# A change to a kernel

A Trainium2 kernel in Tile. Each change is traced through the code before it is run; then its result is given, and at the end why.

## The inputs

From the reference program:

~~~python
D_MODEL = 1024
BATCH = 1
SEQ = 512
DEPTH = 1
CHUNK = 64
Q_BLOCK = 128
ROPE_THETA = 500000.0
EPS = 1e-6
NEG = -1e30
MLA_HEADS = 8
MLA_Q_LORA = 384
MLA_KV_LORA = 256
MLA_NOPE = 64
MLA_ROPE = 32
MLA_V = 64
DSA_HEADS = 8
DSA_HEAD_DIM = 64
DSA_ROT = DSA_HEAD_DIM // 4
IDX_HEADS = 8
IDX_DIM = 64
IDX_ROT = IDX_DIM // 4
DSA_TOPK_MAX = 256
N_GROUPS = 8
EXPERTS_PER_GROUP = 4
N_EXPERTS = N_GROUPS * EXPERTS_PER_GROUP
EXPERT_FF = 256
TOPK_IN_GROUP = 2
IN_SIZES = (
    MLA_Q_LORA,
    MLA_KV_LORA,
    MLA_ROPE,
    DSA_HEADS * DSA_HEAD_DIM,
    DSA_HEADS * DSA_HEAD_DIM,
    DSA_HEADS * DSA_HEAD_DIM,
    IDX_HEADS * IDX_DIM,
    IDX_DIM,
    IDX_HEADS,
    D_MODEL,
    D_MODEL,
)
IN_WIDTH = sum(IN_SIZES)
N_META = 16
CONV_WIDTH = D_MODEL
CONV_KERNEL = 31
RWKV_HEAD = 64
RWKV_HEADS = D_MODEL // RWKV_HEAD
RWKV_WIDTH = RWKV_HEADS * RWKV_HEAD
DECAY_LORA = 64
ICLR_LORA = 64
GATE_LORA = 160
D_FF = 2816
FFN_KERNEL = 3
ALPHA = (2.0 * DEPTH) ** 0.25
def setup_inputs(seed=0):
    out = dict(first_inputs(seed))
    for name, value in second_inputs(seed + 1).items():
        if name != "x":
            out[name + "_2"] = value
    return out
def setup_inputs(seed=0):
    import zlib
    import numpy as np
    out = dict(_drawn_inputs(seed))
    spreads = {}
    factors = {'mla_q_norm_g': 2.944, 'b_router_group': 2.857, 'b_router_expert': 3.609}
    for name, (base, spread) in spreads.items():
        noise = np.random.default_rng([zlib.crc32(name.encode()), seed]).standard_normal(out[name].shape)
        drawn = base * np.exp(spread * noise) if base else spread * noise
        out[name] = __import__('jax').numpy.asarray(drawn.astype(out[name].dtype))
    for name, factor in factors.items():
        out[name] = (out[name] * factor).astype(out[name].dtype)
    return out
~~~

## The kernel

This version passes the check below. Parts that the changes do not touch are left out, as marked.

~~~python
import math
from contextlib import ExitStack
import numpy as np
import concourse.bass as bass
import concourse.tile as tile
from concourse import mybir
from concourse.bass import ds
from concourse._compat import with_exitstack
F32 = mybir.dt.float32
F32R = mybir.dt.float32r
I32 = mybir.dt.int32
AF = mybir.ActivationFunctionType
OP = mybir.AluOpType
# ... lines 14 to 19 left out
D = 1024
# ... lines 21 to 79 left out
def tile_blocks(ctx: ExitStack, tc: tile.TileContext, a, out, dbg=None):
    nc = tc.nc
    V, A, G, TE, SY = nc.vector, nc.scalar, nc.gpsimd, nc.tensor, nc.sync
    X = mybir.AxisListType.X
# ... lines 84 to 86 left out
    sm = front.enter_context(tc.tile_pool(name="small", bufs=1))
    block1 = ExitStack()
    ua, ut, u1 = (block1.enter_context(tc.tile_pool(name=n_, bufs=1, reuse_waits="tile"))
# ... lines 90 to 95 left out
    NU = {"H": 16, "E": 9, "C": 10, "M": 10, "D": 6, "O": 4, "P": 5, "B": 4, "J": 2, "T": 5, "R": 38, "L": 6, "W": 2}
    PS = {"mm": 2, "tp": 1, "sps": 2, "pt": 2, "po": 1}
    def U(tag, name, dt=F32, n=512):
        if tag == "H":
            return up.tile([128, 532], dt, name=name, tag=tag, bufs=NU[tag])
        p = {"T": ut, "M": ua, "D": ua, "O": ua, "P": ua}.get(tag, u1)
        return p.tile([128, 512], dt, name=name, tag=tag, bufs=NU[tag])[:, :n]
    def ps(tag, name="ps", n=512):
        return (pm if tag in ("mm", "cb") else pb if tag in ("xg", "ms") else pp).tile([128, 512], F32, name=name, tag=tag, bufs=PS[tag])[:, :n]
# ... lines 105 to 116 left out
    def C(name, rows=128):
        g, o, w = _COFF[name]
        return csts[g][:rows, o:o + w]
    load_consts(0)
    ident = C("ident")
# ... lines 122 to 134 left out
        V.tensor_tensor(l, r, h, op=OP.subtract)
# ... lines 136 to 143 left out
    def wtile1(src, kt, n):
        hs, ls = [], []
# ... lines 146 to 159 left out
        TE.matmul(o, lh, rh, start=start, stop=False)
        TE.matmul(o, lh, rl, start=False, stop=False)
        TE.matmul(o, ll, rh, start=False, stop=stop)
    def rsqrt(x, n, mul, eps):
        p = x.shape[0]
        s = sm.tile([128, 18], F32, name="rsA", bufs=2)[:p, :n]
        y = sm.tile([128, 18], F32, name="rsY", bufs=4)[:p, :n]
        t = sm.tile([128, 18], F32, name="rsT", bufs=2)[:p, :n]
        V.tensor_scalar(s, x, mul, eps, op0=OP.mult, op1=OP.add)
        V.tensor_scalar(y.bitcast(I32), s.bitcast(I32), -0.5, float(0x5f3759df), op0=OP.mult, op1=OP.add)
        for i in range(3):
            V.tensor_tensor(t, y, y, op=OP.mult)
            V.scalar_tensor_tensor(t, t, -0.5, s, op0=OP.mult, op1=OP.mult)
            V.scalar_tensor_tensor(y, t, 1.5, y, op0=OP.add, op1=OP.mult)
        return y
# ... lines 175 to 177 left out
        A.activation(y, x, AF.Sqrt, scale=mul, bias=epst[eps][:p])
# ... lines 179 to 204 left out
    (gmix, gq, gkv, gff), _ = vectors("vec1", [[(a["norm_mix_g"][0], 8), (a["mla_q_norm_g"][0], 3),
                                               (a["mla_kv_norm_g"][0], 2), (a["norm_ffn_g"][0], 8)]])
# ... lines 207 to 221 left out
            p = ps("pt")
# ... lines 223 to 249 left out
        V.tensor_tensor(t[0], x1, co, op=OP.mult)
        V.tensor_tensor(t[1], x_2, si, op=OP.mult)
        V.tensor_tensor(t[2], x_2, co, op=OP.mult)
        V.tensor_tensor(t[3], x1, si, op=OP.mult)
# ... lines 254 to 256 left out
    for i in range(3):
        if i < 2:
            wh, wl = load_w(w_in, 256 * i, 256) if i else w0
        else:
            kv = kview(w_in)
            def src(k0, k1, dst):
                SY.dma_start(dst[:, :, :184], kv[:, k0:k1, 488:672])
                SY.dma_start(dst[:, :, 184:], kv[:, k0:k1, 2720:2792])
            wh, wl = wtile1(src, 8, 256)
        def body(bp, p, i=i):
# ... lines 267 to 270 left out
    ssc = sm.tile([128, 16], F32, name="ssc")
# ... lines 272 to 278 left out
    ssq = sm.tile([128, 8], F32, name="ssq")
# ... lines 280 to 283 left out
    kpe = sm.tile([128, 4, 32], F32, name="kpe")
    wi = sm.tile([128, 4, 8], F32, name="wi")
    kiT = U("E", "kiT")
    p = ps("tp")
    for bp in range(2):
# ... lines 289 to 292 left out
        k2 = U("T", "ki2", n=256).rearrange("p (b s j) -> p b s j", b=2, s=2)
# ... lines 294 to 296 left out
        for s in range(2):
            b = 2 * bp + s
            TE.transpose(p[:, b * 128:(b + 1) * 128], k2[:, s].rearrange("p s j -> p (s j)"), ident)
    evac(kiT, p)
    for bp in range(2):
        for s in range(2):
            b = 2 * bp + s
            for ci, c0, c1, r_ in ((0, 0, 256, rq), (1, 0, 128, rq), (1, 128, 256, rk), (2, 24, 152, rk)):
                v_ = CN[ci, bp][:, s, c0:c1]
                V.tensor_scalar(v_, v_, r_[:, b:b + 1], None, op0=OP.mult)
    cq, ck = [], []
    for lst, gv, f, ci, c0 in ((cq, gq, 0, 0, 0), (cq, gq, 1, 0, 128), (cq, gq, 2, 1, 0),
                               (ck, gkv, 0, 1, 128), (ck, gkv, 1, 2, 24)):
        p = ps("tp")
        for b in range(4):
            TE.transpose(p[:, b * 128:(b + 1) * 128], CN[ci, b // 2][:, b % 2, c0:c0 + 128], ident)
        h_, l_ = U("C", "ch", F32R), U("C", "cl", F32R)
        split_t(h_, l_, p, gv[:, f:f + 1])
        lst.append((h_, l_))
    def heads_fm(c0, tag, name):
        wh, wl = load_w(w_in, c0, 256)
        tms = []
        def body(bp, p):
            d = U("T", "tm").rearrange("p (s c) -> p s c", s=2)
# ... lines 321 to 323 left out
            tms.append(d)
        proj_tm(wh, wl, body)
        res = []
        for f in range(2):
            q = ps("tp")
            for b in range(4):
                TE.transpose(q[:, b * 128:(b + 1) * 128], tms[b // 2][:, b % 2, f * 128:(f + 1) * 128], ident)
            t = U(tag, name)
            evac(t, q)
            res.append(t)
# ... lines 334 to 336 left out
    for bi in (1, 2, 3):
        nk = 128 * (bi + 1)
        sc, wk = (ua.tile([128, nk], F32, name=f"{n_}{bi}") for n_ in ("sc", "wk"))
        for h in range(8):
            if h % 2 == 0:
                pq = [ps("sps", n=nk) for _ in range(2)]
# ... lines 343 to 355 left out
        with tc.high_priority(offset=-PTK):
            for r in range(16):
                m8 = sm.tile([128, 8], F32, name="m8", bufs=2)
                V.max(m8, sc if r == 0 else wk)
                V.match_replace(wk, m8, sc if r == 0 else wk, LOW)
            V.tensor_tensor(wk, wk, sc, op=OP.is_equal)
            V.tensor_scalar(wk, wk, NEG, None, op0=OP.mult)
        sel[bi] = wk
    sel[0] = C("zmask")[:, 384:]
    def attention(bi, qf, kf, v, mask, scale, o_sb):
        nk = 128 * (bi + 1)
        po = ps("po")
        for f in range(2):
            ptbs, ss = [], [ps("sps", n=nk) for _ in range(2)]
# ... lines 370 to 372 left out
            for j in (2 * f, 2 * f + 1):
                s = ss[j % 2]
                st = sm.tile([128, 4], F32, name="st", bufs=5)
# ... lines 376 to 380 left out
                pt = ps("pt", n=nk)
                for kb in range(bi + 1):
                    TE.transpose(pt[:, kb * 128:(kb + 1) * 128], pr[:, kb * 128:(kb + 1) * 128], ident)
                ptb = U("B", "ptb", n=nk)
                evac(ptb, pt)
                ptbs.append(ptb)
# ... lines 387 to 393 left out
    wrt = u1.tile([128, 8, 40], F32, name="wrt")
    SY.dma_start(wrt[:, :, 0:8], kview(a["w_router_group"][0]))
    SY.dma_start(wrt[:, :, 8:40], kview(a["w_router_expert"][0]))
    brt = sm.tile([128, 40], F32, name="brt")
    for c0, nn, src in ((0, 8, a["b_router_group"][0]), (8, 32, a["b_router_expert"][0])):
        SY.dma_start(brt[:, c0:c0 + nn], bass.AP(tensor=src.tensor, offset=src.offset, ap=[[0, 128], [1, nn]]))
    cdr = a["conv_dw_2"][0].rearrange("j c -> (j c)")
    (ln_g, ln_b, mus, w0h, a0h, k_k, k_a, r_k, lxg, lxb, cdb, clg, clb, bgh, l1g, l1b, _, _), vec2 = vectors("vec2", [
# ... lines 402 to 409 left out
        V.tensor_scalar(v_, v_, 0.5, None, op0=OP.mult)
    mu1, k_ah, k_a1 = (cp.tile([128, n_], F32, name=f"vec3{i}") for i, n_ in enumerate((27, 8, 8)))
    V.tensor_scalar(mu1, mus, -1.0, 1.0, op0=OP.mult, op1=OP.add)
    V.tensor_scalar(k_ah, k_a, 0.5, None, op0=OP.mult)
# ... lines 414 to 416 left out
    zm = C("zmask")
    w_uq, w_uk, w_uv = a["w_uq"][0], a["w_uk"][0], a["w_uv"][0]
    def mla_proj(i):
        wh, wl = load_w(w_uq, 384 * i, 384, kt=3)
        qT, kT, va, tq = [], [], [], []
        for b in range(4):
            p = ps("mm", n=384)
# ... lines 424 to 426 left out
            t = U("T", "tq", n=384)
# ... lines 428 to 431 left out
            tq.append(t)
        for h in range(4):
            p = ps("tp")
            for b in range(4):
                TE.transpose(p[:96, b * 128:(b + 1) * 128], tq[b][:, h * 96:(h + 1) * 96], ident)
            t = U("M", "qaT")
            evac(t[:96], p[:96])
            qT.append(t)
        cs = slice(256 * i, 256 * i + 256)
        def src(k0, k1, dst):
            SY.dma_start(dst[:, :2], kview(w_uk)[:, :, cs])
            SY.dma_start(dst[:, 2:], kview(w_uv)[:, :, cs])
        wh, wl = wtile1(src, 4, 256)
        tk = []
        for bp in range(2):
            pk, pv = ps("mm"), ps("mm")
# ... lines 448 to 454 left out
            for s in range(2):
                b = 2 * bp + s
                t = U("T", "tk", n=384)
# ... lines 458 to 460 left out
                tk.append(t)
            t = U("M", "va")
            evac(t, pv)
            va.append(t)
        for h in range(4):
            p = ps("tp")
            for b in range(4):
                TE.transpose(p[:96, b * 128:(b + 1) * 128], tk[b][:, h * 96:(h + 1) * 96], ident)
            t = U("M", "kaT")
            evac(t[:96], p[:96])
            kT.append(t)
        return qT, kT, va
    def split_o(ts, tag):
        res = []
        for t in ts:
            h_, l_ = U(tag, "osh", F32R), U(tag, "osl", F32R)
            halve(t, h_, l_)
            res.append((h_, l_))
        return res
    def mla_attn(qkv):
        qT, kT, va = qkv
        o_sb = [U("O", "oa") for _ in range(2)]
        with tc.high_priority(offset=PAT):
# ... lines 484 to 487 left out
            return split_o(o_sb, "C")
    def dsa_proj(i):
# ... lines 490 to 493 left out
        def body(bp, p):
            t = U("D", "vb")
            evac(t.rearrange("p (s c) -> p s c", s=2), p)
            vb.append(t)
        proj_tm(wh, wl, body)
        return qT, kT, vb
    def dsa_attn(qkv):
        qT, kT, vb = qkv
        o_sb = [U("O", "ob") for _ in range(2)]
        with tc.high_priority(offset=PAT):
# ... lines 504 to 509 left out
    def gates(off, c, tag):
        wh, wl = load_w(w_in, off + 256 * c, 256)
        res = []
        for m in range(2):
            ms = slice(m * 128, (m + 1) * 128)
            pg = ps("mm")
            for k in range(8):
                mm3(pg, wh[k][:, ms], wl[k][:, ms], HH[k], HL[k], k == 0, k == 7)
            t = U(tag, "sg")
            A.activation(t, pg, AF.Sigmoid)
            res.append(t)
        return res
    def oproj(w, c2, osp, body):
        wh, wl = load_w(w, 512 * c2, 512, kt=4)
        for m in range(4):
            ms = slice(m * 128, (m + 1) * 128)
            py = ps("mm")
            for k in range(4):
                mm3(py, wh[k][:, ms], wl[k][:, ms], osp[k][0], osp[k][1], k == 0, k == 3)
# ... lines 529 to 540 left out
        V.tensor_tensor(YA[f], py, YA[f], op=OP.mult)
# ... lines 542 to 545 left out
    for c2 in range(2):
        gb = gates(3816, 2 * c2, "T") + gates(3816, 2 * c2 + 1, "T")
        def body(f, py):
# ... lines 549 to 551 left out
            h_, l_ = U("C", "yh", F32R), U("E", "yl", F32R)
            split_t(h_, l_, t)
            Y.append((h_, l_))
        oproj(a["w_o_b"][0], c2, osb, body)
    x2 = {}
    for b in range(4):
        for s in range(2):
            x2[b, s] = U("H", "x2")
            SY.dma_start(x2[b, s][:, :512], x[b * 128:(b + 1) * 128, s * 512:(s + 1) * 512])
    RS, PLG = [], []
    XD = tc.dram_tile([T1, D], F32, name="rows")
    s8 = sm.tile([128, 8], F32, name="ssf")
    s4 = sm.tile([128, 4], F32, name="ssfs")
    def logits(bp, c):
        if c == 0:
            PLG.append(ps(("tp", "po")[bp]))
        plg = PLG[bp]
        p = ps("pt")
        for b in range(2):
            xb = x2[2 * bp + b, c // 2][:, (c % 2) * 256:(c % 2 + 1) * 256]
            for f in range(2):
                TE.transpose(p[:, (2 * b + f) * 128:(2 * b + f + 1) * 128], xb[:, f * 128:(f + 1) * 128], ident)
# ... lines 574 to 585 left out
    warm = sm.tile([1, 1], F32, name="warm")
    for c in range(4):
# ... lines 588 to 590 left out
        for bp in range(2):
            p = ps("mm")
# ... lines 593 to 605 left out
    RS += [rs4[:, :2], rs4[:, 2:]]
    lg = sm.tile([128, 4, 40], F32, name="lg")
    for bp in range(2):
        bs = slice(2 * bp, 2 * bp + 2)
        V.tensor_tensor(lg[:, bs], PLG[bp][:, :80].rearrange("p (b e) -> p b e", b=2),
                        RS[bp][:, :, None].to_broadcast([128, 2, 40]), op=OP.mult)
    V.tensor_tensor(lg, lg, brt[:, None, :].to_broadcast([128, 4, 40]), op=OP.add)
    block1.close()
    if dbg:
        for b in range(4):
            for s in range(2):
                dbg(f"x2_{b}{s}", x2[b, s][:, :512])
    block1 = ExitStack()
    ue, wa, wb = (block1.enter_context(tc.tile_pool(name=n_, bufs=1, reuse_waits="tile"))
                  for n_ in ("unitse", "wtsa", "wtsb"))
    ua = ut = u1 = block1.enter_context(tc.tile_pool(name="unitsm", bufs=1, reuse_waits="tile"))
# ... lines 622 to 628 stand in the diff
    E_, GR = 32, 8
    wctr = [-1]
    xv = {(b, s): x2[b, s][:, :512] for b in range(4) for s in range(2)}
    w_g, w_u, w_d = a["w_gate"][0], a["w_up"][0], a["w_down"][0]
    def wexp(src, kt):
        n = 1024 // kt
        res = []
        for k0 in range(0, src.shape[1], kt):
            wctr[0] = (wctr[0] + 1) % NWE
            wp, nb = (wa, NWA) if wctr[0] < NWA else (wb, NWE - NWA)
            t = wp.tile([128, 1024], F32, name="we", bufs=nb).rearrange("p (k c) -> p k c", k=kt)
            SY.dma_start(t, src[:, k0:k0 + kt])
            res += [t[:, k] for k in range(kt)]
        return res
    def load_pair(pr_):
        e = 2 * pr_
        def rows4(w):
            return w.rearrange("(s p k) c -> s p k c", s=2, p=128)
        return ([[sum((wexp(rows4(w[e + s])[i], 4) for i in range(2)), []) for s in range(2)] for w in (w_g, w_u)]
                + [[wexp(kview(w_d[e + s]), 1) for s in range(2)]])
    def bcast_row(src, t):
        SY.dma_start(t, bass.AP(tensor=src.tensor, offset=src.offset, ap=[[0, 128], [1, 512]]))
    TB = u1.tile([128, 4, 68], F32R, name="tab")
    V.tensor_copy(TB[:, :, 0::3][:, :, :2], C("tok")[:, :, None].to_broadcast([128, 4, 2]))
    halve(rs4[:, :, None], TB[:, :, 1:2], TB[:, :, 2:3])
    gperm = u1.tile([128, 2, 4], F32, name="gperm")
    SY.dma_start(gperm, a["norm_ffn_g"][0].rearrange("(s p k) -> p s k", s=2, p=128))
# ... lines 656 to 661 left out
    def first_max(v, n, down, name):
        m = st(name + "m", 1)
        V.reduce_max(m, v, axis=X)
        o = st(name + "o", n)
        V.tensor_tensor(o, v, m.to_broadcast([128, 4, n]), op=OP.is_equal)
        V.tensor_tensor(o, o, C(down)[:, None, :].to_broadcast([128, 4, n]), op=OP.mult)
        k = st(name + "k", 1)
        V.reduce_max(k, o, axis=X)
        V.tensor_tensor(o, o, k.to_broadcast([128, 4, n]), op=OP.is_equal)
# ... lines 671 to 677 left out
    V.reduce_sum(ig, tt.rearrange("p b g e -> p b e g"), axis=X)
    o1, m1 = first_max(ig, 4, "down4", "e1")
    ig2 = st("ig2", 4)
    V.scalar_tensor_tensor(ig2, o1, LOW, ig, op0=OP.mult, op1=OP.add)
# ... lines 682 to 688 left out
    V.tensor_tensor(d4, o1, o2, op=OP.add)
# ... lines 690 to 693 left out
    ppos = ps("ms")
    f2 = "p b e -> p (b e)"
    TE.matmul(ppos[:, :128], C("tri"), Sl.rearrange(f2), start=True, stop=False)
# ... lines 697 to 701 left out
    cmax = sm.tile([128, 1], F32, name="cmax")
    V.reduce_max(cmax, ppos[:, 128:160], axis=X)
    cnt = sm.tile([128, 1], I32, name="cnt")
    V.tensor_copy(cnt, cmax)
    slot = C("slot")
    def onehots(qd):
        oh = []
        for bp in range(2):
            t = U("T" if qd else "Z", "oh", F32R).rearrange("p (s e j) -> p s e j", s=2, e=4)
            for s in range(2):
                b = 2 * bp + s
                V.tensor_tensor(t[:, s], slot[:, None, :].to_broadcast([128, 4, 64]),
                                pos[:, b, 4 * qd:4 * qd + 4, None].to_broadcast([128, 4, 64]), op=OP.is_equal)
                oh.append(t[:, s].rearrange("p e j -> p (e j)"))
        return oh
    oh0 = onehots(0)
    ex = st("ex", 8)
    V.tensor_tensor(ex, gl, gm.to_broadcast([128, 4, 8]), op=OP.subtract)
    A.activation(ex, ex, AF.Exp)
    sg_ = st("sgr", 1)
    V.reduce_sum(sg_, ex, axis=X)
    V.reciprocal(sg_, sg_)
    w1, w2, e2 = st("w1", 1), st("w2", 1), st("e2x", 1)
    V.tensor_tensor(e2, m2, m1, op=OP.subtract)
    A.activation(e2, e2, AF.Exp)
    V.tensor_scalar(w1, e2, 1.0, None, op0=OP.add)
    V.reciprocal(w1, w1)
    V.tensor_tensor(w2, w1, e2, op=OP.mult)
    V.tensor_tensor(w1, w1, sg_, op=OP.mult)
    V.tensor_tensor(w2, w2, sg_, op=OP.mult)
    c4 = st("c4", 4)
    V.tensor_tensor(c4, o1, w1.to_broadcast([128, 4, 4]), op=OP.mult)
    V.tensor_tensor(d4, o2, w2.to_broadcast([128, 4, 4]), op=OP.mult)
    V.tensor_tensor(c4, c4, d4, op=OP.add)
    spread(Cw, c4)
    if dbg:
        dbg("Cw", Cw)
    halve(Cw, TB[:, :, 4:36], TB[:, :, 36:68])
    A.activation(warm, ex[:1, 0, :1], AF.Silu)
    def gather(pr_, oh):
        pt = ps("ms", n=68)
        o0 = (pr_ % 2) * 128
        for b in range(4):
            TE.matmul(pt, oh[b][:, o0:o0 + 128], TB[:, b], start=(b == 0), stop=(b == 3))
        ix = u1.tile([128, 1], I32, name="ix", bufs=4)
# ... lines 747 to 762 stand in the diff
            xs = xr[:, 512 * s:512 * s + 512].rearrange("p (f k) -> p k f", k=4)
            for k in range(4):
                TE.transpose(p[:, k], xs[:, k], ident)
# ... lines 766 to 773 stand in the diff
            for k in range(8):
                for s in range(2):
                    TE.matmul(pg[s * 64:(s + 1) * 64, c0:c0 + 256], XG[k][:, s * 64:(s + 1) * 64],
                              w[s][k], start=(k == 0), stop=(k == 7))
        hd = U("T", "hd")
        A.activation(hd[:, :256], pg[:, :256], AF.Silu, scale=cw[:, 0:1])
        V.scalar_tensor_tensor(hd[:, 256:], pg[:, 256:], cw[:, 1:2], hd[:, :256], op0=OP.mult, op1=OP.mult)
        p = ps("ms")
        for f in range(2):
            TE.transpose(p[:, f * 128:(f + 1) * 128], hd[:, 256 + f * 128:256 + (f + 1) * 128], ident)
        hT = U("T", "hT", n=256)
        evac(hT, p[:, :256])
        yp = []
        for hf in range(2):
            py = ps("py")
            for f in range(2):
                for s in range(2):
                    TE.matmul(py[s * 64:(s + 1) * 64], hT[:, f * 128 + s * 64:f * 128 + (s + 1) * 64],
                              wd[s][f][:, hf * 512:(hf + 1) * 512], start=(f == 0), stop=(f == 1))
# ... lines 793 to 800 stand in the diff
            t = U(tags[i], "wo")
            if src.shape[2] == 256:
                SY.dma_start(t.rearrange("p (k c) -> p k c", k=2), src[:, 2 * i:2 * i + 2])
            else:
                SY.dma_start(t, src[:, i // 2, (i % 2) * 512:(i % 2 + 1) * 512])
            res.append(t)
        return res
    nmax = nc.values_load(cnt[0:1, 0:1], min_val=0, max_val=T1)
    with tc.If(nmax > _CAP):
        xp = {}
        for b in range(4):
            for s in range(2):
                xp[b, s] = U("A", "xp")
                SY.dma_start(xp[b, s], XD[b * 128:(b + 1) * 128, s * 512:(s + 1) * 512])
        with tc.For_i(0, E_, 1) as ei:
            wg, wu, wd = (wover(w_[ds(ei, 1)].rearrange("o (k p) c -> p (o k) c", p=128), t_)
                          for w_, t_ in ((w_g, "XXXX"), (w_u, "XXXX"), (w_d, "OOOO")))
            pe_ = sm.tile([128, 4, 3], F32, name="pe_")
            V.tensor_copy(pe_[:, :, 0:1], pos[:, :, ds(ei, 1)])
            V.tensor_copy(pe_[:, :, 1:2], Cw[:, :, ds(ei, 1)])
            for bp in range(2):
                V.tensor_copy(pe_[:, 2 * bp:2 * bp + 2, 2:3], RS[bp][:, :, None])
            for r in range(4):
                oh = U("T", "fo").rearrange("p (b j) -> p b j", b=4)
                sh = sm.tile([128, 8], F32, name="sh", bufs=1)
                for b in range(4):
                    for hf in range(2):
                        V.tensor_scalar(sh[:, 2 * b + hf:2 * b + hf + 1], pe_[:, b, 0:1],
                                        float(BIG + _CAP + 128 * r + 64 * hf), None, op0=OP.subtract)
                        V.tensor_scalar(oh[:, b, hf * 64:(hf + 1) * 64], C("slot64"), sh[:, 2 * b + hf:2 * b + hf + 1],
                                        None, op0=OP.is_equal)
                pg = ps("pg")
                for k in range(8):
                    p = ps("cb", n=128)
                    fs = slice((k % 4) * 128, (k % 4 + 1) * 128)
                    for b in range(4):
                        TE.matmul(p, xp[b, k // 4][:, fs], oh[:, b], start=(b == 0), stop=(b == 3))
                    xg = U("T", "fx", n=128)
                    V.tensor_scalar(xg, p, gff[:, k:k + 1], None, op0=OP.mult)
                    TE.matmul(pg[:, 0:256], xg, wg[k // 2][:, k % 2 * 256:k % 2 * 256 + 256], start=(k == 0), stop=(k == 7), skip_group_check=True)
                    TE.matmul(pg[:, 256:512], xg, wu[k // 2][:, k % 2 * 256:k % 2 * 256 + 256], start=False, stop=(k == 7), skip_group_check=True)
                pc = ps("ms")
                for b in range(4):
                    TE.matmul(pc[:, 0:3], oh[:, b], pe_[:, b], start=(b == 0), stop=(b == 3))
                cw = sm.tile([128, 2], F32, name="fcw", bufs=1)
                V.tensor_copy(cw, pc[:, 1:3])
                V.tensor_tensor(cw[:, 0:1], cw[:, 0:1], cw[:, 1:2], op=OP.mult)
                hd = U("T", "fh")
                A.activation(hd[:, :256], pg[:, :256], AF.Silu, scale=cw[:, 1:2])
                V.scalar_tensor_tensor(hd[:, 256:], pg[:, 256:], cw[:, 0:1], hd[:, :256], op0=OP.mult, op1=OP.mult)
                p = ps("cb")
                for f in range(2):
                    TE.transpose(p[:, f * 128:(f + 1) * 128], hd[:, 256 + f * 128:256 + (f + 1) * 128], ident)
                hT = U("T", "ft", n=256)
                V.tensor_copy(hT, p[:, :256])
                p = ps("cb")
                for b in range(4):
                    TE.transpose(p[:, b * 128:(b + 1) * 128], oh[:, b], ident)
                oT = U("T", "fot")
                V.tensor_copy(oT, p)
                for hf in range(2):
                    py = ps("py")
                    for f in range(2):
                        TE.matmul(py, hT[:, f * 128:(f + 1) * 128], wd[2 * f + hf],
                                  start=(f == 0), stop=(f == 1))
                    yb = U("T", "fy")
                    V.tensor_copy(yb, py)
                    for b in range(4):
# ... lines 869 to 893 stand in the diff
                for hf in range(2):
                    p = ps("cb")
                    for i, (oht, yp) in enumerate(YP):
                        TE.matmul(p, oht[:, bs], yp[hf][0], start=(i == 0), stop=False)
                        TE.matmul(p, oht[:, bs], yp[hf][1], start=False, stop=(i == 1))
                    V.tensor_tensor(xv[b, hf], p, xv[b, hf], op=OP.add)
    gfin = [U("X", "gfin") for _ in range(2)]
    for s in range(2):
        bcast_row(a["final_norm_g"][s * 512:(s + 1) * 512], gfin[s])
    N2 = 528
    TY = 12
    xl, HH, HL = [], [], []
    def entry_stats(b):
        xl.append([U("A", "xl") for _ in range(2)])
        sx, s2, sv = (sm.tile([128, 2], F32, name=n_, bufs=2) for n_ in ("sx", "s2", "sv"))
        mn, rn = sm.tile([128, 1], F32, name="mn", bufs=2), sm.tile([128, 2], F32, name="rn", bufs=2)
        for s in range(2):
            A.activation(U("T", "junk"), xv[b, s], AF.Square, accum_out=s2[:, s:s + 1])
# ... lines 912 to 914 left out
        for s in range(2):
            A.activation(U("T", "junk"), xl[b][s], AF.Square, bias=mn, accum_out=sv[:, s:s + 1])
        V.tensor_scalar(s2, s2, 1e-5, 0.5 * D * 1e-5 * EPS, op0=OP.mult, op1=OP.add)
        V.tensor_tensor(s2, s2, sv, op=OP.add)
# ... lines 919 to 923 left out
        A.activation(xl[b][1], xl[b][1], AF.Identity, scale=rn[:, 0:1], bias=rn[:, 1:2])
    def entry_turn(bp):
        for f in range(0, 8, 2):
            p = ps(("xg", "ms", "cb", "cb")[f // 2])
            for f2 in range(2):
                for b in range(2):
                    TE.transpose(p[:, (2 * f2 + b) * 128:(2 * f2 + b + 1) * 128],
                                 xl[2 * bp + b][f // 4][:, ((f + f2) % 4) * 128:((f + f2) % 4 + 1) * 128], ident)
            for k in range(f, f + 2):
                if bp == 0:
                    HH.append(U("H", "hh", F32R)[:, :N2])
                    HL.append(U("H", "hl", F32R)[:, :N2])
                    halve(mf[:, k], HH[k][:, :16], HL[k][:, :16])
                t = U("T", "hv", n=256)
                q = p[:, (k - f) * 256:(k - f + 1) * 256]
                if k % 2:
                    V.tensor_scalar(t, q, ln_g[:, k:k + 1], ln_b[:, k:k + 1], op0=OP.mult, op1=OP.add)
                else:
                    A.activation(t, q, AF.Identity, scale=ln_g[:, k:k + 1], bias=ln_b[:, k:k + 1])
                cs = slice(16 + bp * 256, 16 + (bp + 1) * 256)
                A.activation(HH[k][:, cs], t, AF.Copy)
                (G if False else V).tensor_tensor(HL[k][:, cs], t, HH[k][:, cs], op=OP.subtract)
# ... lines 946 to 953 left out
    sm = ctx.enter_context(tc.tile_pool(name="small2", bufs=1, reuse_waits="tile"))
    TYN = N2 - TY
# ... lines 956 to 964 left out
    def m2ps(n=264):
        return [m1ps()[:, :n] for _ in range(2)]
# ... lines 967 to 974 left out
    def wtile(pieces, kt, n):
        r = w2p.tile([128, 1024], F32, name="wr", bufs=NU["W"])[:, :kt * n]
        rv = r.rearrange("p (k c) -> p k c", k=kt)
        for ksl, csl, src in pieces:
            SY.dma_start(rv[:, ksl, csl], src)
# ... lines 980 to 1005 left out
    def lerp(ps, mi, rows=128):
# ... lines 1007 to 1009 left out
        for p, q1, q0, d_ in hv(ps, q[:, 1:], q, d):
            A.activation(q1, p[:rows], AF.Copy, scale=mus[:rows, mi:mi + 1])
# ... lines 1012 to 1017 left out
    for m in range(3):
# ... lines 1019 to 1026 left out
        if m == 0:
            A.activation(d[:64], d[:64], AF.Tanh)
            lo_w, lo_a = (UX("L", n_, N2, 5, F32R) for n_ in ("low", "loa"))
            A.activation(lo_w[:64], d[:64], AF.Copy)
            V.tensor_tensor(lo_w[64:], d[:64], lo_w[:64], op=OP.subtract)
            A.activation(lo_a[64:], d[64:], AF.Copy)
            V.tensor_tensor(lo_a[:64], d[64:], lo_a[64:], op=OP.subtract)
            continue
        A.activation(d, d, AF.Tanh, scale=0.5)
        V.tensor_scalar(d, d, 0.5, 0.5, op0=OP.mult, op1=OP.add)
# ... lines 1037 to 1039 left out
        else:
            lo_x = UX("L", "lox", N2, 5, F32R)
            A.activation(lo_x[:32], d, AF.Copy)
            V.tensor_tensor(lo_x[32:64], d, lo_x[:32], op=OP.subtract)
            A.activation(lo_x[64:96], d, AF.Copy)
# ... lines 1045 to 1053 left out
    ARI = [UX("ARI", "ARI", 1024, 2) for _ in range(2)]
    LL = UX("LL", "LL", 2048)
    Q0S = [UX("Q0", "Q0", 256, 2) for _ in range(2)]
    SI = [UX("SI", "SI", 128, 3) for _ in range(3)]
    lwh, lwl = (u2.tile([128, 256], F32R, name=n_, bufs=1) for n_ in ("lwh", "lwl"))
    for t in ARI:
        tv = t.rearrange("p (c x n) -> p c x n", c=4, n=64)
        for o, x_ in ((0, 0), (64, 2)):
            G.tensor_copy(tv[o:o + 64, :, x_], ident[o:o + 64, None, o:o + 64].to_broadcast([64, 4, 64]))
# ... lines 1063 to 1065 left out
    for t in SI:
        G.tensor_copy(t[64:128, 0:64], ident[64:128, 64:128])
        G.tensor_copy(t[0:64, 64:128], ident[0:64, 0:64])
    V.tensor_scalar(lwl, ident[:, 0:1].to_broadcast([128, 256]), 0.0, None, op0=OP.mult)
    LL = c8(LL)
    def stage_p(j, z):
# ... lines 1072 to 1075 left out
        for q in range(3):
# ... lines 1077 to 1080 left out
            rkv.append(lerp(p, 8 * q + j))
        z.r, z.k, z.v = rkv
        lr = u2.tile([128, 256], F32, name="lwr", bufs=1)
        for i, w_ in enumerate((wdu, aup)):
            for p0 in (0, 64):
                SY.dma_start(lr[p0:p0 + 64, i * 128:(i + 1) * 128], w_[:, cs])
        A.activation(lwh, lr, AF.Copy)
        for p0, c0 in ((0, 0), (64, 128)):
            V.tensor_tensor(lwl[p0:p0 + 64, c0:c0 + 128], lr[p0:p0 + 64, c0:c0 + 128], lwh[p0:p0 + 64, c0:c0 + 128],
                            op=OP.subtract)
        gr = u2.tile([128, 256], F32, name="lgr", bufs=1)
        SY.dma_start(gr[:, :128], gup[:128, cs])
        for p0 in (0, 32, 64):
            SY.dma_start(gr[p0:p0 + 32, 128:], gup[128:, cs])
        gh, gl = (u2.tile([128, n_], F32R, name=n__, bufs=2) for n_, n__ in ((256, "lgh"), (128, "lgl")))
        halve(gr[:, :128], gh[:, :128], gl)
        A.activation(gh[:96, 128:], gr[:96, 128:], AF.Copy)
        V.tensor_tensor(gh[64:96, 128:], gr[64:96, 128:], gh[64:96, 128:], op=OP.subtract)
# ... lines 1099 to 1108 left out
        A.activation(lw, lw, AF.Copy, scale=-0.5 * math.exp(-0.5), bias=-0.5 * math.exp(-0.5))
# ... lines 1110 to 1112 left out
        A.activation(an, ka, AF.Copy, scale=-0.5, bias=-0.5)
        A.activation(ka, ka, AF.Identity, scale=k_ah[:, jj], bias=k_a1[:, jj])
        z.lw, z.an, z.ka = lw, an, ka
    def stage_x(j, z):
        jj = slice(j, j + 1)
        r_, k_, v_, lw, an = z.r, z.k, z.v, z.lw, z.an
        P_ = P1("P")
        V.tensor_tensor_scan(lw, smask, lw, 0.0, op0=OP.mult, op1=OP.add)
        A.activation(P_, lw, AF.Exp)
        PC = z.PC = u2.tile([128, 9], F32, name="PC", bufs=3)
        A.activation(PC[:, 0:8], P_[:, 79::64], AF.Copy)
        A.activation(PC[:, 8:9], P_[:, 15:16], AF.Copy)
        iP = lw
        A.activation(iP, lw, AF.Exp, scale=-1.0)
        sq = P1("sq")
        A.activation(sq, k_, AF.Square, scale=k_k[:, jj])
        for s in range(2):
            s_ = slice(s * 264, (s + 1) * 264)
            pn = xps()[:, :264]
            TE.matmul(pn, C("blk"), sq[:, s_], start=True, stop=True)
# ... lines 1133 to 1135 left out
        BK = [c4(UX("BK", "BK", 512, 2)) for _ in range(2)]
# ... lines 1137 to 1139 left out
        for i in range(2):
# ... lines 1141 to 1144 left out
            A.activation(AR[i][:, :, 3, 0:1], kc[:, :, 0:1], AF.Copy, scale=k_k[:, jj])
            V.tensor_tensor(AR[i][:, :, 1], c4(r_[:, t0:t0 + 256]), c4(P_[:, t0:t0 + 256]), op=OP.mult)
        V.scalar_tensor_tensor(AR0[:, 1:16], k_[:, 1:16], k_k[:, jj], P_[:, 0:15], op0=OP.mult, op1=OP.mult)
        A.activation(AR0[:, 0:1], k_[:, 0:1], AF.Copy, scale=k_k[:, jj])
        V.tensor_tensor(AR0[:, 32:48], r_[:, 0:16], P_[:, 0:16], op=OP.mult)
        t = P1("ba")
        V.scalar_tensor_tensor(t, k_, k_k[:, jj], an, op0=OP.mult, op1=OP.mult)
        V.tensor_tensor(t, t, sq, op=OP.mult)
        k2 = z.ka
        V.tensor_tensor(k2, k_, k2, op=OP.mult)
# ... lines 1155 to 1159 left out
        SA = [c8(UX("SA", "SA", 512, 2)) for _ in range(2)]
        QQ = [UX("QQ", "QQ", 1024, 2).rearrange("p (c x n) -> p c x n", c=4, n=64) for _ in range(2)]
        for i in range(2):
            pp_ = [c4(xps()) for _ in range(2)]
            for c in range(4):
                for h in range(2):
                    hs = slice(h * 64, (h + 1) * 64)
                    TE.matmul(pp_[h][:, c], BK[i][hs, c], AR[i][hs, c, 1::2], start=True, stop=True)
            for h in range(2):
                V.tensor_tensor(QQ[i][:, :, 1 + h], pp_[h][:, :, 0:64],
                                C("cmask")[:, None, 64:128].to_broadcast([128, 4, 64]), op=OP.mult)
                V.tensor_tensor(SA[h][:, 4 * i:4 * i + 4], pp_[h][:, :, 64:128],
                                C("cmask")[:, None, 0:64].to_broadcast([128, 4, 64]), op=OP.mult)
            pt = c4(xps())
            for c in range(4):
                TE.transpose(pt[:, c], BK[i][:, c], ident)
            A.activation(QQ[i][:, :, 0::3], pt.rearrange("p c (h n) -> p c h n", h=2), AF.Copy)
# ... lines 1177 to 1179 left out
        for h in range(2):
            p = p0[:64, h * 64:(h + 1) * 64]
            TE.matmul(p, BK0[h * 64:(h + 1) * 64], AR0[h * 64:(h + 1) * 64], start=True, stop=True)
            V.tensor_tensor(SC0[:, h], p, C("cmask0", 64), op=OP.mult)
            A.activation(Q0[:64, 64 + 64 * h:96 + 64 * h], SC0[:, h, 32:64], AF.Copy)
# ... lines 1185 to 1187 left out
        TE.matmul(pv[0:16, 0:128], v_[:, 0:16], C("cen"), start=True, stop=True)
        A.activation(WV0[32:48], pv[0:16, 0:128].rearrange("p (h v) -> p h v", h=2), AF.Copy)
        pv = c4(xps())
        for c in range(4):
            TE.matmul(pv[:, c], v_[:, 16 + 128 * c:144 + 128 * c], C("cen"), start=True, stop=True)
        for o in range(2):
            A.activation(LL[64:128, o::2, 64:192], pv[o * 64:(o + 1) * 64], AF.Copy)
        V.scalar_tensor_tensor(r_, r_, r_k[:, jj], k2, op0=OP.mult, op1=OP.mult)
        bv = z.bv = UX("bv", "bv", N2, 2)
        for s in range(2):
            pb = xps()
            s_ = slice(s * 264, (s + 1) * 264)
            TE.matmul(pb[:, :264], C("blk"), r_[:, s_], start=True, stop=True)
            V.tensor_tensor(bv[:, s_], pb[:, :264], v_[:, s_], op=OP.mult)
        pt = p0[:, 256:384]
        TE.transpose(pt[:64, 0:128], BK0, ident)
        A.activation(Q0[:64].rearrange("p (x n) -> p x n", n=64)[:, 0::3],
                     pt[:64, 0:128].rearrange("p (h n) -> p h n", h=2), AF.Copy)
        RT = c8(UX("RT", "RT", 1024))
        for i in range(2):
            p = c4(xps())
            for c in range(4):
                TE.transpose(p[:64, c], AR[i][:, c, 3], ident)
            for h in range(2):
                hs = slice(h * 64, (h + 1) * 64)
                A.activation(RT[hs, 4 * i:4 * i + 4, hs], p[:64, :, hs], AF.Copy)
# ... lines 1214 to 1218 left out
        for h in range(2):
            hs = slice(h * 64, (h + 1) * 64)
            A.activation(RT[hs, :, 64 - h * 64:128 - h * 64], p[hs], AF.Copy)
# ... lines 1222 to 1226 left out
        A.activation(LV0, p[:, 0:64], AF.Copy)
        NX = UX("NX", "NX", 512, 3).rearrange("p (c w t) -> p c w t", c=8, w=2)
        NX0 = S1("NX0")[:, :64].rearrange("p (w t) -> p w t", w=2)
        id32 = C("id32")
        G.memset(NX0[:, 0], 0.0)
        for h in range(2):
            for q in range(2):
                qs, po_ = slice(q * 32, q * 32 + 32), h * 64 + q * 32
                A.activation(NX[po_:po_ + 32, :, 0], SA[h][qs, :, q * 32:q * 32 + 32], AF.Copy)
            V.tensor_copy(NX0[h * 64:h * 64 + 32, 0], SC0[0:32, h, 0:32])
        for st_ in range(5):
# ... lines 1238 to 1252 left out
            if not last:
                A.activation(nx[:, :, 0], p[:, :, 0], AF.Copy)
# ... lines 1255 to 1309 left out
        for i in range(2):
            p = c4(xps())
            for c in range(4):
                for h in range(2):
                    hs = slice(h * 64, (h + 1) * 64)
# ... lines 1315 to 1330 left out
    def stage_y(j, z):
# ... lines 1332 to 1353 left out
        V.reduce_sum(vs, sq, axis=X)
# ... lines 1355 to 1357 left out
        for c0, c1 in ((0, 1), (1, 9)):
            pt = c8(yps())
            for c in range(c0, c1):
                for h in range(2):
                    hs, ts = slice(64 * h, 64 * h + 64), slice(64 - 64 * h, 128 - 64 * h)
# ... lines 1363 to 1415 left out
    def ln_fm(ts, body, order):
        hs = [[t[:, s * M2:(s + 1) * M2] for t in ts] for s in range(2)]
# ... lines 1418 to 1452 left out
        return tc.high_priority(offset=tc.cur_priority - (B0 + STEP * j + OFF[stage]))
# ... lines 1454 to 1482 left out
    def U(tag, name, dt=F32):
        return (up if tag == "H" else u3).tile([128, 532], dt, name=name, tag=tag, bufs=NU[tag])
# ... lines 1485 to 1488 left out
    for j in range(7):
        r_, l_, h_ = U("R", "osr")[:, :TYN], U("R", "osl", F32R)[:, :TYN], U("R", "osh", F32R)[:, :TYN]
# ... lines 1491 to 1497 left out
        A.activation(t, t, AF.Silu, scale=clg[:, f:f + 1], bias=clb[:, f:f + 1])
# ... lines 1499 to 1518 left out
    with tc.high_priority(offset=OFF["r"]):
# ... lines 1520 to 1524 left out
        V.tensor_tensor(YR[f], sg, YR[f], op=OP.add)
# ... lines 1526 to 1531 left out
    def wo_half(f, s, wh, wl):
        p = m1ps()[:, :M2]
        cs, hs = slice(s * M2, (s + 1) * M2), slice(TY + s * M2, TY + (s + 1) * M2)
# ... lines 1535 to 1585 left out
    def last_norm(b, sums):
# ... lines 1587 to 1596 left out
        r_ = q[:, 1:2]
# ... lines 1598 to 1669 left out
~~~

## The check

Each version is built for the chip and then run in the instruction-level simulator with its race detector on. The run must end, and the outputs must be finite and agree with the reference within bounds. A version can fail by a data race, a semaphore race, a deadlock, NaN or inf, wrong values, a read of memory that it has not written, or a refusal by the build. The simulator fills memory that was never written with NaN and refuses most reads of bytes that still belong to an earlier tile. Tile gives a tile its slot at its first write; tiles of one tag take their slots in the order in which the code first writes them, while other ready work may be reordered; a deadlock over slots is found when the kernel is built.

## Change 1, to the kernel above

~~~diff
--- before.py
+++ after.py
@@ -622,7 +622,7 @@
     pp = block1.enter_context(tc.tile_pool(name="psumm", bufs=1, space=PSUM, reuse_waits="tile"))
     pb = block1.enter_context(tc.tile_pool(name="psumd", bufs=1, space=PSUM, reuse_waits="tile"))
     pm = block1.enter_context(tc.tile_pool(name="psumc", bufs=1, space=PSUM, reuse_waits="tile"))
-    NU.update({"A": 8, "X": 8, "O": 4, "T": 7, "Z": 4})
+    NU.update({"A": 8, "X": 8, "O": 4, "T": 6, "Z": 4})
     PS.update({"xg": 1, "pg": 2, "py": 2, "ms": 1, "cb": 2})
     csts[2] = ue.tile([128, _CWS[2]], F32, name="cst2")
     load_consts(2)
@@ -747,16 +747,16 @@
         V.tensor_copy(ix, pt[:, 0:1])
         xr = u1.tile([128, 1024], F32, name="xr", bufs=3)
         G.indirect_dma_start(xr, None, XD[:, :], bass.IndirectOffsetOnAxis(ap=ix[:, :1], axis=0))
-        tb = u1.tile([128, 68], F32, name="tb", bufs=3)
+        tb = u1.tile([128, 68], F32, name="tb", bufs=5)
         A.activation(tb, pt, AF.Copy)
-        oht = U("T", "oht", F32R)
-        V.tensor_scalar(oht, C("iota"), tb[:, 0:1], None, op0=OP.is_equal)
-        cw = sm.tile([128, 2], F32, name="cw", bufs=4)
+        cw = u1.tile([128, 2], F32, name="cw", bufs=4)
         V.tensor_tensor(cw[:, 0:1], tb[:, 1:2], tb[:, 2:3], op=OP.add)
         for s in range(2):
             hs, e = slice(64 * s, 64 * s + 64), 4 + 2 * pr_ + s
             V.tensor_tensor(cw[hs, 1:2], tb[hs, e:e + 1], tb[hs, e + 32:e + 33], op=OP.add)
         V.tensor_tensor(cw[:, 1:2], cw[:, 0:1], cw[:, 1:2], op=OP.mult)
+        return xr, tb, cw
+    def turn(xr):
         XG = []
         for s in range(2):
             p = ps("xg").rearrange("p (k j) -> p k j", k=4)
@@ -766,8 +766,8 @@
             t = U("X", "xg").rearrange("p (k j) -> p k j", k=4)
             V.tensor_tensor(t, p, gperm[:, s, :, None].to_broadcast([128, 4, 128]), op=OP.mult)
             XG += [t[:, k] for k in range(4)]
-        return oht, cw, XG
-    def pair(pr_, oht, cw, XG):
+        return XG
+    def pair(pr_, tb, cw, XG):
         wg, wu, wd = load_pair(pr_) if pr_ else first
         pg = ps("pg")
         for c0, w in ((0, wg), (256, wu)):
@@ -793,8 +793,12 @@
             h_, l_ = U("O", "yph", F32R), U("Z", "ypl", F32R)
             split_t(h_, l_, py)
             yp.append((h_, l_))
+        oht = U("T", "oht", F32R)
+        V.tensor_scalar(oht, C("iota"), tb[:, 0:1], None, op0=OP.is_equal)
         return oht, yp
     first = load_pair(0)
+    RG = [gather(i, oh0) for i in range(2)]
+    XN = turn(RG[0][0])
     def wover(src, tags):
         res = []
         for i in range(4):
@@ -869,25 +873,37 @@
                         p = ps("cb")
                         TE.matmul(p, oT[:, b * 128:(b + 1) * 128], yb, start=True, stop=True)
                         V.tensor_tensor(xv[b, hf], p, xv[b, hf], op=OP.add)
-    mt = [U("T", "meta")[:16] for _ in range(2)]
-    st6 = sm.tile([16, 12], F32, name="st6")
-    mv = sm.tile([16, 2], F32, name="mv")
-    for s in range(2):
-        SY.dma_start(mt[s], a["meta_tokens_2"][:, s * 512:(s + 1) * 512])
-        V.bn_stats(st6[:, 6 * s:6 * s + 6], mt[s])
-    V.bn_aggr(mv, st6)
-    r_ = rsqrt(mv[:, 1:2], 1, 1.0, 1e-5)
-    pmt = ps("ms")
-    for s in range(2):
-        V.tensor_scalar(mt[s], mt[s], mv[:, 0:1], r_, op0=OP.subtract, op1=OP.mult)
+    def meta_rows():
+        mt = [U("T", "meta")[:16] for _ in range(2)]
+        st6 = sm.tile([16, 12], F32, name="st6")
+        mv = sm.tile([16, 2], F32, name="mv")
+        for s in range(2):
+            SY.dma_start(mt[s], a["meta_tokens_2"][:, s * 512:(s + 1) * 512])
+            V.bn_stats(st6[:, 6 * s:6 * s + 6], mt[s])
+        V.bn_aggr(mv, st6)
+        r_ = rsqrt(mv[:, 1:2], 1, 1.0, 1e-5)
+        pmt = ps("ms")
+        for s in range(2):
+            V.tensor_scalar(mt[s], mt[s], mv[:, 0:1], r_, op0=OP.subtract, op1=OP.mult)
+        for f in range(8):
+            TE.transpose(pmt[:, f * 16:(f + 1) * 16], mt[f // 4][:, (f % 4) * 128:(f % 4 + 1) * 128], ident[:16, :16])
+            V.tensor_scalar(mf[:, f], pmt[:, f * 16:(f + 1) * 16], ln_g[:, f:f + 1], ln_b[:, f:f + 1],
+                            op0=OP.mult, op1=OP.add)
     mf = u1.tile([128, 8, 16], F32, name="mf")
-    for f in range(8):
-        TE.transpose(pmt[:, f * 16:(f + 1) * 16], mt[f // 4][:, (f % 4) * 128:(f % 4 + 1) * 128], ident[:16, :16])
-        V.tensor_scalar(mf[:, f], pmt[:, f * 16:(f + 1) * 16], ln_g[:, f:f + 1], ln_b[:, f:f + 1],
-                        op0=OP.mult, op1=OP.add)
     for qd in range(8):
-        oh = onehots(qd) if qd else oh0
-        YP = [pair(2 * qd + i, *gather(2 * qd + i, oh)) for i in range(2)]
+        YP = []
+        for i in range(2):
+            pr_ = 2 * qd + i
+            if pr_ % 2 == 0 and pr_ < 14:
+                oh = onehots(qd + 1)
+                RG += [gather(pr_ + 2 + k, oh) for k in range(2)]
+            _, tb, cw = RG[pr_]
+            xg = XN
+            if pr_ < 15:
+                XN = turn(RG[pr_ + 1][0])
+            YP.append(pair(pr_, tb, cw, xg))
+        if qd == 2:
+            meta_rows()
         with tc.high_priority(offset=-200):
             for b in range(4):
                 bs = slice(b * 128, (b + 1) * 128)
~~~

### Trace

1. The diff, hunk by hunk.
 - `NU.update`: tag T goes from 7 to 6 slots. X stays 8, O 4, Z 4, A 8.
 - `gather`: `tb` has 5 buffers, `cw` moves from `sm` to `u1`, and `oht` leaves. It returns `xr, tb, cw`.
 - `turn(xr)`: a new function that transposes into PSUM tag `xg` and writes two X tiles.
 - `pair`: takes `tb`, and writes `oht` (T) at its end.
 - After `first = load_pair(0)`: `RG` holds gathers 0 and 1, and `XN = turn(RG[0][0])`. Both now stand before `wover` and `tc.If`.
 - The meta rows become `meta_rows()`, called at qd 2. `mf` is created before the loop.
 - The qd loop gathers two pairs ahead and turns one pair ahead.

2. T with 6 slots, main loop. Trip qd 0 writes in this order: `oh` twice (for qd 1), then `hd`, `hT`, `oht` for pair 0, then `hd`, `hT`, `oht` for pair 1. That is eight tiles on six slots. The seventh, pair 1's `hT`, needs one free slot. The two `oh` tiles are last read by the `TE.matmul(pt, oh[b]...)` of gathers 2 and 3, which come earlier in the code and need nothing from pair 1. The two `oht` tiles stay live until the combine, so at most two slots are pinned when the next `oh` pair is written. At qd 2 `meta_rows` adds two T tiles beside two live `oht` tiles, four in all. At qd 7 `pr_ < 14` is false for 14, so no `oh` is written. T does not block here.

3. `xr`, 3 slots. Gathers 0 and 1 take two before the loop, and `turn(RG[0][0])` reads the first. At `pr_` 0, gathers 2 and 3 take the third slot and xr 0's slot, whose reads precede them. At `pr_` 2, xr 4 and 5 take the slots of xr 1 (turned at `pr_` 0) and xr 2 (turned at `pr_` 1). At `pr_` 14 nothing is gathered. Every reuse follows the last read.

4. `tb`, 5 slots, and `cw`, 4. At `pr_` 0 four of each are live. At `pr_` 2, `tb` 4 takes the fifth slot and `tb` 5 the slot of `tb` 0, whose last read is `V.tensor_scalar(oht, C("iota"), tb[:, 0:1]...)` in pair 0. `cw` 4 and 5 reuse `cw` 0 and 1, last read in pairs 0 and 1. All those reads precede. The added `tb` and `cw` bytes are far below the 2 KiB per partition that T gives back.

5. Indices and names. `RG` starts with two entries and grows by two at even `pr_` up to 12, giving 16. `RG[pr_ + 1]` at `pr_` 14 is entry 15, which exists; `pr_` 15 skips `turn`. `mf` is bound before `meta_rows()` is called, and only later code such as `halve(mf[:, k], ...)` reads it. `oht` takes `tb` column 0 as a [P,1] scalar in SBUF, which the VectorE operand rules allow.

6. PSUM. `ms` has one buffer: `pt` of a gather is read by `ix` and `tb` copies, then freed before pair's transposes. `xg` has one buffer, evacuated in `turn` by `V.tensor_tensor(t, p, gperm...)`. No PSUM tile stays open over the If.

7. X, 8 slots, in the main loop alone: `turn` writes two per pair and runs one pair ahead, so four are live. Enough.

8. X across the If. `XN = turn(RG[0][0])` writes two tiles of tag X before `with tc.If(nmax > _CAP)`. Their readers are `TE.matmul(pg[...], XG[k][:, ...], w[s][k], ...)` in `pair(0, ...)`, after the If. In the earlier order no X tile was live at the If, since the first `XG` was written in the qd loop. Which X tiles does the If take? `wover` runs with tags "XXXX" for `w_g` and "XXXX" for `w_u`: `t = U(tags[i], "wo")` four times each. That is eight tiles on `NU["X"]` = 8, in the same pool `u1`.

9. Are the eight needed together? In each of the four `r` trips, k runs 0 to 7 and reads `wg[k // 2]` and `wu[k // 2]`. So wg tile 0 is last read at r = 3, and r = 0 already reads wu tile 3. No wg tile can be released before all four wu tiles are written. Eight simultaneous slots are required, and two are held by `XN`, so six are free. wg takes four, wu 0 and wu 1 take two, and wu 2 has none.

10. Can the holders be released first? That requires pair 0's gate and up matmuls to run before the If. They write `pg = ps("pg")`. The If also writes `pg` tiles and stands earlier in the code. Tiles of one tag are first written in code order, so pair 0's `pg` follows the If's `pg` writes. Those need wu's slots. The If is also one discrete unit, so pair 0 cannot be interleaved into it. The cycle is: wu 2 waits for `XN`'s release, that release waits for pair 0's matmuls, and these come after the If that holds wu 2. Whether the branch is taken at run time does not matter, since its slots are allocated at build.

11. T and O inside the If, for completeness. `fo`, `fh`, `ft`, `fot`, `fy` and one `fx` make six, and the `fx` tiles are dead before `fh` is read out, so six serve. The four `wd` tiles fill O, and no `yph` is written before the If. Z holds only `oh0`. No second blockage appears there.

12. Weighing. Main-loop rotation of T, `xr`, `tb`, `cw` and PSUM closes. The X tag needs ten slots over the If and has eight, on every schedule, with no unseen line between that could change the count: `NU.update` and `wover` are printed. The forecast is a slot deadlock found when the kernel is built, before any value is computed.

Verdict before the run: it deadlocks (chance of passing: 4 in 100).

### Result

The version deadlocked.

~~~text
DeadlockException: Deadlock detected!
Tile ps_6086 (needed by I-6087, InstMatmult from kernel.py::765) is waiting for a slot of tag 'xg' of pool 'psumd' (bufs=1); all of that tag's slots are held by ps_6079.
Tile wo_5415 (needed by I-5386, BassTileConditionalBlock from kernel.py::813) is waiting for a slot of tag 'X' of pool 'unitsm' (bufs=8); only 2 of that tag's slots are held (by xg_5363, xg_5370), but this control-flow block can't start until as many are free as its body uses.
Tile we_6184 (needed by I-6185, InstDMACopy from kernel.py::640) is waiting for a slot of tag 'we' (without tag= or offset=, a tile's tag is its name) of pool 'wtsa' (bufs=16); all of that tag's slots are held by we_5298, we_5300, we_5302, we_5304, we_5306, we_5308, we_5310, we_5312, we_5314, we_5316, we_5318, we_5320, we_6168, we_6170, we_6172, we_6174.
Tile we_6456 (needed by I-6457, InstDMACopy from kernel.py::640) is waiting for a slot of tag 'we' (without tag= or offset=, a tile's tag is its name) of pool 'wtsb' (bufs=4); all of that tag's slots are held by we_6176, we_6178, we_6180, we_6182.
If the tiles on a line above must be live at the same time, raise bufs= for their tag or give some of them another tag.
  line 1682, in kernel: with tile.TileContext(nc) as tc:
~~~

## Trying a fix

Steps 8 to 10 found this fault. The message's `wo_5415` is `wover`'s tile, tag 'X', bufs=8; the holders `xg_5363` and `xg_5370` are the two tiles of `XN`. The 'xg' and 'we' lines are likely consequences. The first `turn` has to follow the If; the gathers can stay ahead.

~~~diff
--- before.py
+++ after.py
@@ -799,5 +799,4 @@
     first = load_pair(0)
     RG = [gather(i, oh0) for i in range(2)]
-    XN = turn(RG[0][0])
     def wover(src, tags):
         res = []
@@ -891,4 +890,5 @@
                             op0=OP.mult, op1=OP.add)
     mf = u1.tile([128, 8, 16], F32, name="mf")
+    XN = turn(RG[0][0])
     for qd in range(8):
         YP = []
~~~

No X tile is live at the If, so its eight `wo` tiles fit; in the loop four X tiles are live on eight slots. `xr` 0 stays live across the If, but gathers 2 and 3 still come after its turn, so three slots serve. The remaining risks are the If's demand on six T slots and an unseen space total after `tb` grew and `cw` moved to `u1`. No T tile is held at the If, which favours a pass. Chance of passing: 87 in 100.

The patched version passed the check.

The pass bears out that the two X tiles held over the If made the fault, and that the If's T demand and the space total fit. It does not show that the first `turn` has to follow the If, as the try says: that order is enough while `wover` and `xg` share eight slots, but it is not the only cure. It was not run on a chip. The patch cures the fault for the check. It gives up only the place of pair 0's turn ahead of the If. Both early gathers stay ahead of the If, and the loop still turns one pair ahead. Giving `wover` or `xg` other slots is another place to mend.

## Why change 1 failed

The rule comes from the message: a control-flow block cannot start until, of a tag whose tiles its body itself first writes, as many slots are free as the body uses. The body's `wover` calls use all of `NU["X"]`, so any X tile held across the If blocks it. In the earlier kernel the same `wover` lines were safe because no X tile was written before the If.

On a chip. The build stops while the instructions are being ordered, so no program exists and nothing reaches a chip.

The trace in hindsight. Steps 8 to 10 decided it: two X tiles held, eight wanted, eight slots.

Step 10 is false in "wu 2 waits for `XN`'s release" and in "the If that holds wu 2", and step 9 in "wg takes four, wu 0 and wu 1 take two". By the message the conditional block itself waits before it starts, with only two slots held, so no wg or wu tile ever gets one. The count of ten against eight stands.

The failing build named neither T, `xr`, `tb` nor `cw`. The patched version keeps the new counts for these tags and passes, which agrees with the closings of steps 2 to 4. Lines left out between `NU.update` and the If were taken to write no tile of the counted tags; for X the message bears this out, since it lists only the two `xg` holders.

To carry over. When a prefetch is moved ahead of a Tile `If` whose body does not use its tiles, add the slots its tiles hold across the block to those the body uses of the same tag, and compare the sum with `bufs`, whether or not the branch is taken.
